# A change to a kernel

A Trainium2 kernel in raw Bass. Each change is traced through the code before it is run; then its result is given, and at the end why.

## The inputs

From the reference program:

~~~python
D_MODEL = 1024
BATCH = 1
SEQ = 256
DEPTH = 2
N_META = 16
CONV_GROUPS = 8
CONV_GROUP_DIM = 64
D_CONV = CONV_GROUPS * CONV_GROUP_DIM
CONV_WIDTH = 3
MLA_HEADS = 8
QK_NOPE = 64
QK_ROPE = 32
V_HEAD = 64
Q_LORA = 256
KV_LORA = 128
D_MLA = MLA_HEADS * V_HEAD
ROPE_BASE = 10000.0
Q_BLOCK = 128
NEG_INF = -1e30
D_FF = 2816
N_BRANCH = 2
ALPHA = (2 * DEPTH) ** 0.25
BETA = (8 * DEPTH) ** -0.25
LN_EPS = 1e-5
RMS_EPS = 1e-6
IN_SPLITS = (D_CONV, D_CONV, D_CONV, Q_LORA, KV_LORA, QK_ROPE, D_MODEL, D_MODEL)
D_IN = sum(IN_SPLITS)
CHUNK = 64
N_BRANCH_2 = 3
POOL_GROUPS = 4
POOL_GW = 128
POOL_W = POOL_GROUPS * POOL_GW
POOL_WINDOWS = (2, 4, 8, 16)
ML_HEADS = 4
ML_DH = 128
ML_W = ML_HEADS * ML_DH
CONV_W = 4
FOX_HEADS = 8
FOX_DH = 64
FOX_W = FOX_HEADS * FOX_DH
N_EXPERTS = 8
TOP_K = 2
D_FF_EXPERT = 3584
MOE_BLOCK = 128
NORM_EPS = 1e-6
IN_SIZES = (POOL_W, ML_W, ML_W, ML_W, ML_W, ML_HEADS, ML_HEADS, FOX_W, FOX_W, FOX_W, FOX_HEADS, N_BRANCH_2 * D_MODEL)
def setup_inputs(seed=0):
    out = dict(first_inputs(seed))
    for name, value in second_inputs(seed + 1).items():
        if name != "x":
            out[name + "_2"] = value
    return out
def setup_inputs(seed=0):
    import zlib
    import numpy as np
    out = dict(_drawn_inputs(seed))
    spreads = {}
    factors = {'mix_b_gate': 8.0,
     'q_norm_g': 8.0,
     'kv_norm_g': 6.786,
     'ml_b_i_2': 64.0,
     'moe_b_router_2': 3.671}
    for name, (base, spread) in spreads.items():
        noise = np.random.default_rng([zlib.crc32(name.encode()), seed]).standard_normal(out[name].shape)
        drawn = base * np.exp(spread * noise) if base else spread * noise
        out[name] = __import__('jax').numpy.asarray(drawn.astype(out[name].dtype))
    for name, factor in factors.items():
        out[name] = (out[name] * factor).astype(out[name].dtype)
    return out
~~~

## The kernel

This version passes the check below. Parts that the changes do not touch are left out, as marked.

~~~python
from contextlib import ExitStack
import numpy as np
import concourse.bass as bass
from concourse import mybir
F32 = mybir.dt.float32
F16 = mybir.dt.float16
U32 = mybir.dt.uint32
I32 = mybir.dt.int32
ALU = mybir.AluOpType
ACT = mybir.ActivationFunctionType
AX = mybir.AxisListType
P = 128
D = 1024
# ... lines 14 to 16 left out
T1 = SEQ + META
T2 = SEQ
DEPTH = 2
FF = 2816
FC = FF // P
FFE = 3584
EC = FFE // P
EXPERTS = 8
HEADS1 = 8
NOPE, ROPE, VH = 64, 32, 64
# ... lines 27 to 37 left out
DOWN_COLS = 256
DOWN_BLOCKS = D // DOWN_COLS
DOWN_GROUPS = 4
class Phase:
    def __init__(self, first, units, size, base, after, gates):
        self.first, self.units, self.size, self.base, self.after, self.gates = first, units, size, base, after, gates
def schedule(rows, first, vec, act, gates, behind):
# ... lines 45 to 47 left out
    for name, units, size, who, outputs, up in rows:
        out[name] = Phase(first + at, units, size, vec if who == "vec" else act, sizes[at + units:at + units + 2], gates)
# ... lines 50 to 52 left out
        gates += outputs if up else 0
    return out, first + at, vec, act, gates
ROWS1 = [
    ("up1", FC, UNIT, "vec", FC, True),
    ("down1", 2 * KC, FC // 2 * P, "vec", KC, False),
# ... lines 58 to 63 left out
    ("up2", FC, UNIT, "vec", FC, True),
    ("down2", 2 * KC, FC // 2 * P, "vec", KC, False),
# ... lines 66 to 75 left out
DENSE2 = [("up", FC, UNIT, "vec", FC, True), ("down", 2 * KC, FC // 2 * P, "vec", KC, False)]
EXPERT2 = [("up", EC, UNIT, "vec", EC, True), ("down", DOWN_BLOCKS * DOWN_GROUPS, EC // DOWN_GROUPS * DOWN_COLS, "vec", 0, False)]
S1, L_UNITS, L_VEC, L_ACT, L_GATES = schedule(ROWS1, 0, 0, 0, 0, [UNIT, UNIT])
# ... lines 79 to 85 left out
V_END0 = S21["branch"].base
# ... lines 87 to 96 left out
def over_units(eng, phase, quads, body, loop=True):
# ... lines 98 to 106 left out
def over_units_ahead(eng, phase, quads, split, take, loop=True):
# ... lines 108 to 126 left out
def allocate(nc, ctx):
    k = Core()
    def sb(name, shape, dt):
        return ctx.enter_context(nc.sbuf_tensor(name, shape, dt))
# ... lines 131 to 139 left out
    ff = sb("ff", [P, EC * T2], F32)
    k.a_hi1 = ff[:, 0:FC * T1 // 2].bitcast(F16).rearrange("p (c t) -> p c t", t=T1)
    k.a_lo1 = ff[:, FC * T1 // 2:FC * T1].bitcast(F16).rearrange("p (c t) -> p c t", t=T1)
    k.a_hi2 = ff[:, 0:EC * T2 // 2].bitcast(F16).rearrange("p (c t) -> p c t", t=T2)
    k.a_lo2 = ff[:, EC * T2 // 2:EC * T2].bitcast(F16).rearrange("p (c t) -> p c t", t=T2)
    k.a_hi3 = ff[:, 0:EC * P // 2].bitcast(F16).rearrange("p (c t) -> p c t", t=P)
    k.a_lo3 = ff[:, EC * P // 2:EC * P].bitcast(F16).rearrange("p (c t) -> p c t", t=P)
# ... lines 147 to 162 left out
    k.d_hi = mix[:, 4 * D:4 * D + DOWN_COLS // 2].bitcast(F16)
    k.d_lo = mix[:, 4 * D + DOWN_COLS // 2:4 * D + DOWN_COLS].bitcast(F16)
    at = 4 * D + DOWN_COLS
# ... lines 166 to 180 left out
    k.pt = ff[:, at:at + 2 * 432].rearrange("p (b t) -> p b t", t=432)
    at += 2 * 432
    k.gm = ff[:, at:at + 2 * T2].rearrange("p (b t) -> p b t", t=T2)
    k.stat = sb("stat", [P, 2, 8], F32)
    k.std = k.sq[:, 6:8, :]
    k.rstd = sb("rstd", [P, 2, T1], F32)
    k.gp = sb("gp", [P, 2, 16], F32)
    k.gx = sb("gx", [P, 2, 16], F32)
    k.ge = sb("ge", [P, 2, 16], F32)
    k.gl = sb("gl", [P, 2, 16], F32)
    k.lf = sb("lf", [P, 2, 12], F32)
    k.cum = sb("cum", [P, 2, 12], F32)
    k.gbias = sb("gbias", [P, DEPTH, 16], F32)
    k.wr = sb("wr", [P, KC, EXPERTS], F32)
    k.rb = sb("rb", [P, EXPERTS], F32)
    k.lg = sb("lg", [P, 2, EXPERTS], F32)
    k.top = sb("top", [P, 2, 8], F32)
    k.topi = sb("topi", [P, 2, 8], U32)
    k.topf = sb("topf", [P, 2, 8], F32)
    k.rt = sb("rt", [P, 2, 8], F32)
    k.ga = sb("ga", [P, 2, EXPERTS], F32)
    k.gb = sb("gb", [P, 2, EXPERTS], F32)
    k.gates = sb("gates", [P, 2, EXPERTS], F32)
# ... lines 204 to 209 stand in the diff
    k.slot_col = sb("slot_col", [P, 1], F32)
    k.ms = sb("ms", [P, 2, 4], F32)
    k.rows = sb("rows", [N1, P], F32)
    k.col = sb("col", [P, N1], F32)
    k.rows2 = sb("rows2", [N2, DEPTH, P], F32)
    k.col2 = sb("col2", [P, DEPTH, N2], F32)
    k.pscale = sb("pscale", [P, DEPTH, 4], F32)
    k.ident = sb("ident", [P, P], F32)
    k.tri = sb("tri", [P, P], F32)
    k.ntri = sb("ntri", [P, 2 * P], F32)
    k.mask = sb("mask", [P, 3 * P], F32)
    k.mean_w = sb("mean_w", [P, P], F32)
    k.ones = sb("ones", [P, P], F32)
    k.cos = sb("cos", [P, T1], F32)
    k.sin = sb("sin", [P, T1], F32)
    k.rot = sb("rot", [P, ROPE], F32)
    k.place = sb("place", [ROPE, 2, QK], F32)
    k.icnt = sb("icnt", [P, 4, 16], F32)
    k.eidx = sb("eidx", [P, EXPERTS], F32)
    k.eps = sb("eps", [P, 3], F32)
    k.ps = ctx.enter_context(nc.psum_tensor("ps", [P, 8, 512], F32))
    k.loaded = [sem(f"loaded{j}") for j in range(SLOTS)]
    k.fox_loaded = [sem(f"fox_loaded{j}") for j in range(SLOTS)]
# ... lines 233 to 235 left out
    k.vec_evac = sem("vec_evac")
    k.act_evac = sem("act_evac")
    k.silu_ready = sem("silu_ready")
    k.ff_ready = sem("ff_ready")
# ... lines 240 to 307 left out
    k.down_hi_ready = sem("down_hi_ready")
# ... lines 309 to 327 left out
def sp_program(sp, k, i, out):
# ... lines 329 to 336 left out
    def chunks(w, c0, c, n0, n):
        return w[c0 * P:(c0 + c) * P, :][:, bass.ds(n0, n)].rearrange("(c p) n -> p c n", p=P)
    def up(phase, q, w_gate, w_up, gate0, up0):
        def unit(trip, j, g, q):
            u = (trip * SLOTS + j) * P
            slot(g, q, (KC, P), chunks(w_gate, 0, KC, u + gate0, P), (KC, P), chunks(w_up, 0, KC, u + up0, P))
        over_units(sp, phase, q, unit)
    def down(phase, q, w, fc):
        half, part = fc // 2, fc // 4
        cut = [(0, part), (part, half - part)]
        def unit(trip, j, g, q):
            m = (trip * 2 + j // 2) * P
            at = (j % 2) * half
            (a0, an), (b0, bn) = cut
            slot(g, q, (an, P), chunks(w, at + a0, an, m, P), (bn, P), chunks(w, at + b0, bn, m, P))
        over_units(sp, phase, q, unit)
    def wide(phase, q, w, col):
        def unit(trip, j, g, q):
            c = col(trip, j)
            slot(g, q, (KC // 2, 256), chunks(w, 0, KC // 2, c, 256), (KC // 2, 256), chunks(w, KC // 2, KC // 2, c, 256))
# ... lines 357 to 359 left out
    with sp.Fori(0, DEPTH) as l:
        q = l * (L_UNITS // SLOTS)
        up(S1["up1"], q, i["ffn1_w_up"][l], i["ffn1_w_up"][l], 0, FF)
        down(S1["down1"], q, i["ffn1_w_down"][l], FC)
# ... lines 364 to 366 left out
        for u in range(16):
            c0 = u * 256 if u < 8 else 1952 + (u - 8) * 256
            slot(win.first + u % SLOTS, q + u // SLOTS, (KC // 2, 256), chunks(w_in, 0, KC // 2, c0, 256),
                 (KC // 2, 256), chunks(w_in, KC // 2, KC // 2, c0, 256))
        for u in range(2):
            n = 4 * QK
            slot(S1["uq"].first + u, q, (1, n), chunks(i["w_uq"][l], 0, 1, u * n, n), (1, n), chunks(i["w_uq"][l], 1, 1, u * n, n))
# ... lines 374 to 376 left out
        def branch(trip, j, g, q):
            m = (trip * SLOTS + j) * P
            slot(g, q, (4, P), chunks(i["w_br_conv"][l], 0, 4, m, P), (4, P), chunks(i["w_br_mla"][l], 0, 4, m, P))
        over_units(sp, S1["branch"], q, branch)
        wide(S1["wo"], q, i["w_o"][l], over)
        up(S1["up2"], q, i["ffn2_w_up"][l], i["ffn2_w_up"][l], 0, FF)
        down(S1["down2"], q, i["ffn2_w_down"][l], FC)
    for l in range(DEPTH):
# ... lines 385 to 388 left out
        slot(g, 0, (KC, 8), chunks(w_in, 0, KC, 2560, 8), (KC, 8), chunks(w_in, 0, KC, 4104, 8))
# ... lines 390 to 395 left out
        def branch2(trip, j, g, q):
            m = (trip * SLOTS + j) * P
            slot(g, q, (4, P), chunks(i["w_br_pool_2"][l], 0, 4, m, P), (4, P), chunks(i["w_br_ml_2"][l], 0, 4, m, P))
            dst = k.w32[:, g % SLOTS, 8 * P:12 * P].rearrange("p (c n) -> p c n", n=P)
            sp.dma_start(dst, chunks(i["w_br_fox_2"][l], 0, 4, m, P)).then_inc(k.fox_loaded[g % SLOTS], 16)
        over_units(sp, s["branch"], 0, branch2)
        wide(s["wout"], 0, i["w_out_2"][l], lambda t, j: (t * SLOTS + j) * 256)
        if l == 0:
            up(s["up"], 0, i["ff_w_gate_2"][0], i["ff_w_up_2"][0], 0, 0)
            down(s["down"], 0, i["ff_w_down_2"][0], FC)
    def moe_round(r):
        with sp.Fori(0, EXPERTS) as e:
            q = (e + r * EXPERTS) * (E_UNITS // SLOTS)
            up(SE["up"], q, i["moe_w_gate_2"][0][e], i["moe_w_up_2"][0][e], 0, 0)
            w = i["moe_w_down_2"][0][e]
            n = EC // DOWN_GROUPS
            def unit(trip, j, g, q):
                c, col = n * j, trip * DOWN_COLS
                slot(g, q, (n // 2, DOWN_COLS), chunks(w, c, n // 2, col, DOWN_COLS),
                     (n - n // 2, DOWN_COLS), chunks(w, c + n // 2, n - n // 2, col, DOWN_COLS))
            over_units(sp, SE["down"], q, unit)
# ... lines 417 to 421 left out
def act_program(act, k, i, out):
    def split(g, q, size):
# ... lines 424 to 430 left out
        act.activation(k.w_hi[:, s, 0:size], k.w32[:, s, 0:size], ACT.Copy, scale=WS).then_inc(k.hi_ready, 1)
    def unit_used(g, q):
        act.wait_ge(k.unit_done, q * SLOTS + (g + 1 + SLOTS))
    def up(phase, q, vec0, gates0, t):
        def take(trip, j, g, q):
            o = trip * SLOTS + j
            unit_used(g, q)
            act.wait_ge(k.vec_evac, vec0 + o + (phase.base + 1))
            act.activation(k.silu[:, j % 2, 0:t], k.ps[:, 2 * (j % 2), 0:t], ACT.Silu, scale=UNW).then_inc(k.silu_ready, 1)
# ... lines 440 to 442 left out
    def layer_norm(n):
# ... lines 444 to 448 left out
        act.activation(k.x_hi[:, :, :], k.h[:, :, :], ACT.Copy).then_inc(k.x_hi_ready, 1)
    def rms_norm(n, to_parts=True):
# ... lines 451 to 453 left out
        if to_parts:
            act.wait_ge(k.h_ready, 3 * DEPTH + n + 1)
            act.activation(k.x_hi[:, :, 0:T2], k.sq[:, :, 0:T2], ACT.Copy).then_inc(k.x_hi_ready, 1)
    def heads(items0, heads0, blocks, heads, exp, last_rows):
        nb = len(blocks)
        items = heads * nb
        def copy(h):
# ... lines 461 to 463 left out
            if last_rows:
                act.activation(k.pt[:, h % 2, 0:416], k.ps[:, 6 + h % 2, 0:416], ACT.Copy)
                act.activation(k.pt[0:last_rows, h % 2, 416:432], k.ps[0:last_rows, 6 + h % 2, 416:432], ACT.Copy).then_inc(k.pt_ready, 1)
            else:
                act.activation(k.pt[:, h % 2, 0:384], k.ps[:, 6 + h % 2, 0:384], ACT.Copy).then_inc(k.pt_ready, 1)
# ... lines 469 to 506 left out
    for c in range(KC):
        act.wait_ge(k.turned, c + 1)
        act.activation(k.h[:, c, :], k.ps[:, 4 + c % 4, 0:T1], ACT.Copy).then_inc(k.turned_out, 1)
    act.drain()
    act.activation(k.x_hi[:, :, :], k.h[:, :, :], ACT.Copy).then_inc(k.x_hi_ready, 1)
    act.wait_ge(k.cols2_turned, 1)
    for l in range(DEPTH):
        cp = act.activation(k.col2[:, l, :], k.ps[:, 6, l * N2:(l + 1) * N2], ACT.Copy)
# ... lines 515 to 517 left out
    with act.Fori(0, DEPTH) as l:
        q, vec0, act0, gates0 = l * (L_UNITS // SLOTS), l * L_VEC, l * L_ACT, l * L_GATES
# ... lines 520 to 527 left out
        up(S1["up1"], q, vec0, gates0 + S1["up1"].gates, T1)
        ahead_only(S1["down1"], q)
        act.wait_ge(k.vec_turned, l + 2)
        act.activation(k.col[:, :], k.ps[:, 6, 0:N1], ACT.Copy).then_inc(k.vec_ready, 1)
        act.drain()
        layer_norm(l * 3)
        def take_win(u, g, q):
            unit_used(g, q)
            b = 2 * (u % 2)
            if u < 8:
                act.activation(k.mix1[:, 2 * u:2 * u + 2, :], k.ps[:, b:b + 2, 0:T1], ACT.Copy, scale=UNW).then_inc(k.act_evac, 1)
            else:
                for c in range(2):
                    n = 2 * (u - 8) + c
                    a = act.activation(k.mix1[:, 16 + n, :], k.ps[:, b + c, 0:T1], ACT.Sigmoid, scale=UNW,
# ... lines 543 to 552 left out
        act.activation(k.std[:, 0, :], k.ps[:, 4, 0:T1], ACT.Sqrt, bias=k.eps[:, 1:2], scale=float(D) / 256)
        act.activation(k.std[:, 1, :], k.ps[:, 5, 0:T1], ACT.Sqrt, bias=k.eps[:, 1:2], scale=float(D) / 128).then_inc(k.lat_std, 1)
        act.wait_ge(k.lat_normed, l + 1)
        act.activation(k.y_hi[:, 2, 0:3, :], k.sq[:, 3:6, :], ACT.Copy).then_inc(k.lat_hi, 1)
# ... lines 557 to 559 left out
        for u, (name, n_out) in enumerate((("uq", 2), ("uq", 2), ("uk", 4), ("uv", 3))):
            g = S1["uq"].first + u
            split(g + AHEAD, q, later[u])
            for o in range(n_out):
# ... lines 564 to 569 left out
                if name == "uq":
                    h = 4 * u + 2 * o
                    a = act.activation(k.qf[0:QK, h:h + 2, :], k.ps[0:QK, b:b + 2, 0:T1], ACT.Copy, scale=UNW)
                elif name == "uk":
                    a = act.activation(k.kf[0:NOPE, 2 * o:2 * o + 2, :], k.ps[0:NOPE, b:b + 2, 0:T1], ACT.Copy, scale=UNW)
                else:
                    n = QB1[o][1]
                    a = act.activation(k.vt1[0:n, o, :], k.ps[0:n, b, :], ACT.Copy, scale=UNW)
                a.then_inc(k.act_evac, 1)
        heads(l * 24, l * 8, QB1, HEADS1, softmax_exp, META)
        for c in range(4):
            act.wait_ge(k.heads_summed, l * 8 + 2 * c + 2)
            act.activation(k.y_hi[:, 1, c, :], k.ps[:, c, 0:T1], ACT.Copy).then_inc(k.y_hi_ready, 1)
# ... lines 583 to 585 left out
        up(S1["up2"], q, vec0, gates0 + S1["up2"].gates, T1)
        ahead_only(S1["down2"], q)
        layer_norm(l * 3 + 2)
    for l in range(DEPTH):
# ... lines 590 to 592 left out
        else:
            act.wait_ge(k.vec_evac, V_LAYER1 + 2)
        rms_norm(2 * l)
        def take_values(trip, j, g, q):
            unit_used(g, q)
            b = 2 * (j % 2)
            act.activation(k.vtok[:, :, 256 * j:256 * j + 256], k.ps[:, b:b + 2, 0:256], ACT.Copy, scale=UNW).then_inc(k.act_evac, 1)
        over_units_ahead(act, s["values"], 0, split, take_values)
        def take_small(trip, j, g, q):
            unit_used(g, q)
            act.activation(k.gp[:, :, :], k.ps[:, 0:2, 0:16], ACT.Copy, scale=UNW).then_inc(k.act_evac, 1)
        over_units_ahead(act, s["small"], 0, split, take_small)
        def take_plain(trip, j, g, q):
# ... lines 606 to 608 left out
            act.activation(k.mix2[:, bass.ds(c, 2), :], k.ps[:, b:b + 2, 0:T2], ACT.Copy, scale=UNW).then_inc(k.act_evac, 1)
# ... lines 610 to 613 left out
        act.activation(k.gl[:, :, :], k.ge[:, :, :], ACT.Exp, scale=-1.0)
        act.drain()
        act.activation(k.ge[:, :, :], k.gl[:, :, :], ACT.Ln, bias=1.0).then_inc(k.gate_ln, 1)
        def take_gated(trip, j, g, q):
# ... lines 618 to 620 left out
            act.activation(k.mix2[:, bass.ds(c, 2), :], k.ps[:, b:b + 2, 0:T2], ACT.Sigmoid, scale=UNW).then_inc(k.act_evac, 1)
# ... lines 622 to 627 left out
        for o in range(2):
            for c in range(2):
                n = 2 * o + c
                a = act.activation(k.pa[:, n, 0:T2], k.ps[:, 2 * o + c, 0:T2], ACT.Copy, scale=k.pscale[:, l, n:n + 1])
# ... lines 632 to 635 left out
        act.wait_ge(k.heads_summed, h0 + ML_HEADS)
        act.activation(k.sq[:, 0:4, 0:T2], k.ps[:, 0:4, 0:T2], ACT.Square).then_inc(k.ml_squared, 1)
        act.wait_ge(k.ml_mean, l + 1)
        act.activation(k.sq[:, 4:8, 0:T2], k.ps[:, 4:6, :].rearrange("p b (h t) -> p (b h) t", t=T2), ACT.Sqrt, bias=k.eps[:, 1:2],
                       scale=float(D) / P).then_inc(k.ml_std, 1)
        act.wait_ge(k.ml_ready, l + 1)
        act.activation(k.y_hi[:, 1, :, 0:T2], k.sq[:, 0:4, 0:T2], ACT.Copy).then_inc(k.ml_hi, 1)
        heads(i0 + 8, h0 + ML_HEADS, QB2, FOX_HEADS, softmax_exp, 0)
        for c in range(4):
            act.wait_ge(k.heads_summed, h0 + ML_HEADS + 2 * c + 2)
            act.activation(k.y_hi[:, 2, c, 0:T2], k.ps[:, c, 0:T2], ACT.Copy).then_inc(k.y_hi_ready, 1)
        ahead_only(s["branch"], 0)
        ahead_only(s["wout"], 0)
        act.wait_ge(k.vec_evac, s["wout"].base + 4 + 2)
        rms_norm(2 * l + 1, to_parts=l == 0)
        if l == 0:
            up(s["up"], 0, 0, s["up"].gates, T2)
            ahead_only(s["down"], 0)
    act.dma_start(k.final_g, i["final_norm_g_2"].rearrange("(a n) -> a n", a=1).broadcast_to([P, D])).then_inc(k.final_g_loaded, 16)
    act.wait_ge(k.xt_turned, 1)
    act.activation(k.xt_hi[:, :, :], k.ps[:, 0:4, :].rearrange("p (b c) n -> p b (c n)", b=2), ACT.Copy).then_inc(k.xt_hi_ready, 1)
    act.wait_ge(k.lg_ready, 1)
    act.activation(k.rt[:, :, 1], k.rt[:, :, 0], ACT.Exp).then_inc(k.lg_exped, 1)
# ... lines 659 to 671 stand in the diff
            expert(r, e, SE)
        expert(r, EXPERTS - 1, SE_LAST)
    moe_round(0)
    act.wait_ge(k.more_ready, 1)
    more = act.value_load(k.more[0:1, 0:1], min_val=0, max_val=1)
    with act.If(more > 0):
        q1 = EXPERTS * (E_UNITS // SLOTS)
        split(E_FIRST, q1, UNIT)
        split(E_FIRST + 1, q1, UNIT)
        moe_round(1)
    act.wait_ge(k.all_added, 1)
    y = k.ps[:, 4:8, :].rearrange("p (b c) n -> p b (c n)", b=2)
    for b in range(2):
        act.activation(k.squares[:, b, :], y[:, b, :], ACT.Square, accum_out=k.ms[:, b, 0:1])
    act.drain()
    act.activation(k.ms[:, :, 1], k.ms[:, :, 0], ACT.Sqrt, bias=k.eps[:, 1:2], scale=1.0 / D).then_inc(k.final_std, 1)
    for b in range(2):
        act.wait_ge(k.row_ready, b + 1)
        act.dma_start(out[0, b * P:(b + 1) * P, :], k.out_rows[:, b, :]).then_inc(k.stored, 16)
    act.wait_ge(k.stored, 32)
def vec_program(vec, k, i, out):
    def split(g, q, size):
        s = g % SLOTS
# ... lines 695 to 701 left out
    def up(phase, q, gates0, t, factor):
        def take(trip, j, g, q):
            o, b = trip * SLOTS + j, j % 2
            vec.wait_ge(k.silu_ready, gates0 + o + (phase.gates + 1))
            vec.wait_ge(k.ff_ready, gates0 + o + (phase.gates + 1))
            vec.scalar_tensor_tensor(k.prod[:, b, 0:t], k.silu[:, b, 0:t], factor * UNW, k.ps[:, 2 * b + 1, 0:t],
                                     ALU.mult, ALU.mult).then_inc(k.vec_evac, 1)
        over_units_ahead(vec, phase, q, split, take)
    def down(phase, q, add):
        def take(trip, j, g, q):
            if (j % 2) == 1:
                unit_used(g, q)
                add(trip * 2 + j // 2, k.ps[:, 2 * (j // 2), :])
        over_units_ahead(vec, phase, q, split, take)
    def add_scaled(m, acc):
        vec.scalar_tensor_tensor(k.h[:, bass.ds(m, 1), :], k.h[:, bass.ds(m, 1), :], WS * ALPHA, acc[:, 0:T1].unsqueeze(1),
                                 ALU.mult, ALU.add).then_inc(k.vec_evac, 1)
    def add_plain(m, acc):
        x = k.h[:, bass.ds(m, 1), META:T1]
        vec.scalar_tensor_tensor(x, acc[:, 0:T2].unsqueeze(1), UNW, x, ALU.mult, ALU.add).then_inc(k.vec_evac, 1)
# ... lines 722 to 777 left out
    vec.sem_inc(k.vec_evac, 2)
    vec.sem_inc(k.vec_turned, 1)
    vec.sem_inc(k.act_evac, 2)
    vec.sem_inc(k.ff_ready, 2)
# ... lines 782 to 788 left out
    with vec.Fori(0, DEPTH) as l:
        q, gates0 = l * (L_UNITS // SLOTS), l * L_GATES
        up(S1["up1"], q, gates0, T1, 0.5)
        down(S1["down1"], q, add_scaled)
# ... lines 793 to 815 left out
        vec.wait_ge(k.act_evac, l * L_ACT + (S1["uq"].base + 4 + 2))
# ... lines 817 to 829 left out
        def take_branch(trip, j, g, q):
            m, b = trip * SLOTS + j, 2 * (j % 2)
            unit_used(g, q)
            vec.scalar_tensor_tensor(k.tmp[:, 0:1, :], k.ps[:, b:b + 1, 0:T1], UNW, k.mix1[:, bass.ds(m + 16, 1), :], ALU.mult, ALU.mult)
            vec.scalar_tensor_tensor(k.tmp[:, 1:2, :], k.ps[:, b + 1:b + 2, 0:T1], UNW, k.mix1[:, bass.ds(m + 24, 1), :],
                                     ALU.mult, ALU.mult).then_inc(k.vec_evac, 1)
# ... lines 836 to 838 left out
            vec.tensor_copy(k.x_hi[:, bass.ds(m, 1), :], k.tmp[:, 2:3, :])
            vec.drain()
            vec.tensor_tensor(k.x_lo[:, bass.ds(m, 1), :], k.tmp[:, 2:3, :], k.x_hi[:, bass.ds(m, 1), :], ALU.subtract).then_inc(k.merged_ready, 1)
        over_units_ahead(vec, S1["branch"], q, split, take_branch)
        def take_wo(trip, j, g, q):
            c, b = (trip * SLOTS + j) * 2, 2 * (j % 2)
            unit_used(g, q)
            h = k.h[:, bass.ds(c, 2), :]
            vec.scalar_tensor_tensor(h, h, WS * ALPHA, k.ps[:, b:b + 2, 0:T1], ALU.mult, ALU.add).then_inc(k.vec_evac, 1)
# ... lines 848 to 850 left out
        up(S1["up2"], q, gates0, T1, 0.5)
        down(S1["down2"], q, add_scaled)
        vec.drain()
        layer_norm(l * 3 + 2, C1["ln_g"] + 2 * KC, C1["ln_b"] + 2 * KC)
    for l in range(DEPTH):
# ... lines 856 to 860 left out
        vec.wait_ge(k.act_evac, s["small"].base + 1 + 2)
# ... lines 862 to 908 left out
        vec.wait_ge(k.act_evac, s["group"].base + 2 + 2)
# ... lines 910 to 916 left out
        def take_branch2(trip, j, g, q):
            m, b = trip * SLOTS + j, 2 * (j % 2)
            unit_used(g, q)
            for n in range(3):
                a = vec.scalar_tensor_tensor(k.tmp[:, n:n + 1, 0:T2], k.ps[:, b + n // 2:b + n // 2 + 1, 256 * (n % 2):256 * (n % 2) + 256], UNW,
                                             k.mix2[:, bass.ds(m + (24 + 8 * n), 1), :], ALU.mult, ALU.mult)
            a.then_inc(k.vec_evac, 1)
# ... lines 924 to 928 left out
            vec.tensor_copy(k.x_hi[:, bass.ds(m, 1), 0:T2], k.prod[:, 1:2, 0:T2])
            vec.drain()
            vec.tensor_tensor(k.x_lo[:, bass.ds(m, 1), 0:T2], k.prod[:, 1:2, 0:T2], k.x_hi[:, bass.ds(m, 1), 0:T2], ALU.subtract).then_inc(k.merged_ready, 1)
        over_units_ahead(vec, s["branch"], 0, split, take_branch2)
        def take_wout(trip, j, g, q):
            c, b = (trip * SLOTS + j) * 2, 2 * (j % 2)
            unit_used(g, q)
            x = k.h[:, bass.ds(c, 2), META:T1]
            vec.scalar_tensor_tensor(x, k.ps[:, b:b + 2, 0:T2], UNW, x, ALU.mult, ALU.add).then_inc(k.vec_evac, 1)
# ... lines 938 to 940 left out
        if l == 0:
            up(s["up"], 0, 0, T2, 1.0)
            down(s["down"], 0, add_plain)
# ... lines 944 to 972 left out
    for b in range(2):
        vec.scalar_tensor_tensor(k.gates[:, b, :], k.gb[:, b, :], k.rt[:, b, 4:5], k.ga[:, b, :], ALU.mult, ALU.add)
# ... lines 975 to 977 left out
    vec.tensor_tensor(k.xt_lo[:, :, :], k.ps[:, 0:4, :].rearrange("p (b c) n -> p b (c n)", b=2), k.xt_hi[:, :, :], ALU.subtract).then_inc(k.xt_ready, 1)
    def dispatch(r):
        spread = k.ps[:, 0:4, :].rearrange("p b (e t) -> p (b e) t", t=T2)
        vec.wait_ge(k.sel_spread, r + 1)
        if r == 0:
            vec.tensor_reduce(k.most[:, :], spread, AX.XY, ALU.max)
            vec.drain()
            vec.tensor_scalar(k.more[:, :], k.most[:, :], float(P), None, ALU.is_gt).then_inc(k.more_ready, 1)
        vec.tensor_scalar(k.to_token[:, :, :], spread, -float(P * r), k.slot_col[:, 0:1], ALU.add, ALU.is_equal).then_inc(k.choice_ready, 1)
        for b in range(2):
            for e in range(EXPERTS):
                vec.tensor_scalar(k.to_slot[:, b, e, :], k.slots[:, :], float(P * r), k.sel[:, b, e:e + 1], ALU.add, ALU.is_equal)
        vec.wait_ge(k.gate_spread, r + 1)
        for e in range(EXPERTS):
            a = vec.scalar_tensor_tensor(k.squares[:, 0, e * P:e * P + T2 // 2].bitcast(F16), k.to_token[:, e, :], UNW, spread[:, e, :],
                                         ALU.mult, ALU.mult, accum_out=k.slot_gate[:, e:e + 1])
        a.then_inc(k.slots_ready, 1)
    def expert(r, e, sched):
        n = e + r * EXPERTS
        q = n * (E_UNITS // SLOTS)
        vec.wait_ge(k.xe_hi_ready, n + 1)
        vec.tensor_copy(k.x_lo[:, :, 0:P], k.ps[:, 2:4, :].rearrange("p b (c s) -> p (b c) s", s=P)).then_inc(k.xe_ready, 1)
        up(sched["up"], q, n * EC, P, 1.0)
# ... lines 1001 to 1007 stand in the diff
        dispatch(r)
        with vec.Fori(0, EXPERTS - 1) as e:
            expert(r, e, SE)
        expert(r, EXPERTS - 1, SE_LAST)
    moe_round(0)
    more = vec.value_load(k.more[0:1, 0:1], min_val=0, max_val=1)
    with vec.If(more > 0):
        q1 = EXPERTS * (E_UNITS // SLOTS)
        split(E_FIRST, q1, UNIT)
        split(E_FIRST + 1, q1, UNIT)
        moe_round(1)
    vec.wait_ge(k.final_g_loaded, 16)
    vec.wait_ge(k.final_std, 1)
    vec.reciprocal(k.ms[:, :, 2], k.ms[:, :, 1])
    vec.drain()
    y = k.ps[:, 4:8, :].rearrange("p (b c) n -> p b (c n)", b=2)
    for b in range(2):
        vec.scalar_tensor_tensor(k.out_rows[:, b, :], y[:, b, :], k.ms[:, b, 2:3], k.final_g, ALU.mult, ALU.mult).then_inc(k.row_ready, 1)
def pool_program(pool, k, i, out):
    def up(phase, vec0, t, a_hi, a_lo):
        def take(trip, j, g, q):
            o, b = trip * SLOTS + j, j % 2
            pool.wait_ge(k.vec_evac, vec0 + o + (phase.base + 2 + 1))
            pool.sem_inc(k.pool_steps, 1)
            pool.tensor_copy(a_hi[:, bass.ds(o, 1), :], k.prod[:, b:b + 1, 0:t])
            pool.drain()
            pool.tensor_tensor(a_lo[:, bass.ds(o, 1), :], k.prod[:, b:b + 1, 0:t], a_hi[:, bass.ds(o, 1), :], ALU.subtract).then_inc(k.ff_ready, 1)
# ... lines 1035 to 1038 left out
    with pool.Fori(0, DEPTH) as l:
        up(S1["up1"], l * L_VEC, T1, k.a_hi1, k.a_lo1)
        pool.wait_ge(k.act_evac, l * L_ACT + (S1["win"].base + 6 + 2))
# ... lines 1042 to 1057 left out
        up(S1["up2"], l * L_VEC, T1, k.a_hi1, k.a_lo1)
    for l in range(DEPTH):
        s = S20 if l == 0 else S21
        pool.wait_ge(k.act_evac, s["plain"].base + 10 + 2)
# ... lines 1062 to 1101 left out
        if l == 0:
            up(s["up"], 0, T2, k.a_hi2, k.a_lo2)
    def moe_round(r):
        with pool.Fori(0, EXPERTS) as e:
            up(SE["up"], (e + r * EXPERTS) * EC, P, k.a_hi3, k.a_lo3)
# ... lines 1107 to 1111 left out
def pe_program(pe, k, i, out):
    def parts(acc, w_hi, w_lo, x_hi, x_lo, first, last):
        pe.matmul(acc, w_hi, x_hi, start=first, stop=False)
        pe.matmul(acc, w_hi, x_lo, start=False, stop=False)
        return pe.matmul(acc, w_lo, x_hi, start=False, stop=last)
    def chain(acc, s, tiles, x_hi, x_lo, first=True, last=True):
        for n, (c, m, kc) in enumerate(tiles):
            a = parts(acc, k.w_hi[:, s, c:c + m], k.w_lo[:, s, c:c + m], x_hi[:, kc, :], x_lo[:, kc, :],
                      first and n == 0, last and n == len(tiles) - 1)
        return a
    def stand_alone():
        pe.sem_inc(k.pe_steps, 1)
    def weights(g, q):
        pe.wait_ge(k.parts_ready, q * SLOTS + (g + 1 + SLOTS))
    def all_out(vec, act):
        pe.wait_ge(k.vec_evac, vec)
        pe.wait_ge(k.act_evac, act)
    def up(phase, q, vec0, x_hi, x_lo, t):
        def unit(trip, j, g, q):
            s, b = g % SLOTS, 2 * (j % 2)
            weights(g, q)
            pe.wait_ge(k.vec_evac, vec0 + (trip * SLOTS + j) + (phase.base + 1))
            for n in range(2):
# ... lines 1135 to 1145 stand in the diff
                  first=not second, last=bool(second)).then_inc(k.unit_done, 1)
        over_units(pe, phase, q, unit)
    def wide(phase, q, evac, evac0, x_hi, x_lo, t):
        def unit(trip, j, g, q):
            s, b = g % SLOTS, 2 * (j % 2)
            weights(g, q)
            pe.wait_ge(evac, evac0 + (trip * SLOTS + j) + (phase.base + 1))
            for n in range(2):
                a = chain(k.ps[:, b + n, 0:t], s, [(kc * 256 + n * P, P, kc) for kc in range(KC)], x_hi, x_lo)
            a.then_inc(k.unit_done, 1)
        over_units(pe, phase, q, unit)
    def layer_norm(n, vec):
        pe.wait_ge(k.vec_evac, vec)
        for c in range(KC):
            a = pe.matmul(k.ps[:, 4, 0:T1], k.mean_w[:, :], k.h[:, c, :], start=c == 0, stop=c == KC - 1)
        a.then_inc(k.ln_mean, 1)
        pe.wait_ge(k.ln_squared, n + 1)
        for c in range(KC):
            a = pe.matmul(k.ps[:, 5, 0:T1], k.mean_w[:, :], k.sq[:, c, :], start=c == 0, stop=c == KC - 1)
        a.then_inc(k.ln_var, 1)
    def rms_norm(n):
        pe.wait_ge(k.rms_squared, n + 1)
        for c in range(KC):
            a = pe.matmul(k.ps[:, 4, 0:T2], k.mean_w[:, :], k.sq[:, c, 0:T2], start=c == 0, stop=c == KC - 1)
        a.then_inc(k.rms_mean, 1)
    def heads(items0, heads0, qb, kb, heads, score, value, acc, free):
        nb = len(qb)
        items = heads * nb
        def turn(n):
# ... lines 1175 to 1179 left out
            if queries < P:
                stand_alone()
# ... lines 1182 to 1185 left out
        def sum_values(h):
            pe.wait_ge(k.pt_ready, heads0 + h + 1)
            total = qb[-1][0] + qb[-1][1]
            for n, (k0, col, width, q0) in enumerate(kb):
                a = pe.matmul(acc(h, q0, total), value(h, n, width), k.pt[0:width, h % 2, col:col + total - q0],
# ... lines 1191 to 1199 left out
            if n + 2 < items:
                score_next(n + 2)
            turn(n)
            if n >= nb + 1 and (n - nb - 1) % nb == 0:
                sum_values((n - nb - 1) // nb)
        sum_values(heads - 1)
    pe.wait_ge(k.const_loaded, 16 * N_CONST)
    pe.wait_ge(k.consts_set, 1)
    pe.wait_ge(k.tokens_loaded, 32)
    for c in range(KC):
        if c >= 4:
            pe.wait_ge(k.turned_out, c - 3)
        for b, (at, n) in enumerate(((0, META), (META, P), (META + P, P))):
            a = pe.transpose(k.ps[:, 4 + c % 4, at:at + n], k.tokens[0:n, b, c * P:(c + 1) * P], k.ident[0:n, 0:n])
        a.then_inc(k.turned, 1)
    pe.wait_ge(k.rows2_loaded, 16 * 6)
    pe.wait_ge(k.turned_out, KC)
    for l in range(DEPTH):
        a = pe.transpose(k.ps[:, 6, l * N2:(l + 1) * N2], k.rows2[:, l, :], k.ident[0:N2, 0:N2])
    a.then_inc(k.cols2_turned, 1)
    pe.wait_ge(k.cols2_ready, 1)
    with pe.Fori(0, DEPTH) as l:
        q, vec0, act0, gates0 = l * (L_UNITS // SLOTS), l * L_VEC, l * L_ACT, l * L_GATES
# ... lines 1223 to 1232 stand in the diff
        pe.wait_ge(k.x_ready, l * 3 + 2)
        stand_alone()
        wide(S1["win"], q, k.act_evac, act0, k.x_hi, k.x_lo, T1)
        pe.wait_ge(k.lat_squared, l + 1)
        pe.matmul(k.ps[:, 4, 0:T1], k.mean_w[:, :], k.sq[:, 0, :], start=True, stop=False)
        pe.matmul(k.ps[:, 4, 0:T1], k.mean_w[:, :], k.sq[:, 1, :], start=False, stop=True)
        pe.matmul(k.ps[:, 5, 0:T1], k.mean_w[:, :], k.sq[:, 2, :], start=True, stop=True).then_inc(k.lat_mean, 1)
        for n in range(2):
            a = pe.matmul(k.ps[0:QK, 6 + n, 0:T1], k.place[:, n, :], k.mix1[0:ROPE, 15, :], start=True, stop=True)
        a.then_inc(k.kr_placed, 1)
        pe.wait_ge(k.lat_ready, l + 1)
        x_hi, x_lo = k.y_hi[:, 2], k.y_lo[:, 2]
        o = 0
        def acc_free(o):
            pe.wait_ge(k.act_evac, act0 + (S1["uq"].base + o + 1))
        for u in range(2):
            g = S1["uq"].first + u
            weights(g, q)
            for pair in range(2):
                acc_free(o)
                for n in range(2):
                    c = (2 * pair + n) * QK
                    a = chain(k.ps[0:QK, 2 * (o % 2) + n, 0:T1], g % SLOTS, [(kc * 4 * QK + c, QK, kc) for kc in range(2)], x_hi, x_lo)
# ... lines 1256 to 1268 left out
        for b, (first, n, _) in enumerate(QB1):
            acc_free(o)
            acc, t = k.ps[0:n, 2 * (o % 2), :], slice(first, first + n)
            pe.matmul(acc, x_hi[:, 2, t], k.w_hi[:, s, 0:512], start=True, stop=False)
            pe.matmul(acc, x_lo[:, 2, t], k.w_hi[:, s, 0:512], start=False, stop=False)
            a = pe.matmul(acc, x_hi[:, 2, t], k.w_lo[:, s, 0:512], start=False, stop=True)
            a.then_inc(k.unit_done if b == 2 else k.latent_out, 1)
            o += 1
        pe.wait_ge(k.act_evac, act0 + (S1["uq"].base + 4 + 2))
        pe.wait_ge(k.k_full, l + 1)
        r = slice(NOPE, QK)
        for n in range(2):
            if n:
                pe.wait_ge(k.q_rot_used, l * 2 + 1)
            stand_alone()
            for h in range(4):
                a = pe.matmul(k.ps[r, 4 + h, 0:T1], k.rot[r, :], k.qf[r, 4 * n + h, :], start=True, stop=True)
            a.then_inc(k.q_turned, 1)
        pe.wait_ge(k.q_full, l + 1)
        all_out(vec0 + (S1["branch"].base + 2), act0 + (S1["uv"].base + 3 + 2))
        def mla_score(h, j, b, first, queries, keys):
            return pe.matmul(k.ps[0:queries, 4 + b, 0:keys], k.qf[0:QK, h, first:first + queries], k.kf[0:QK, h, 0:keys], start=True, stop=True)
        heads(l * 24, l * 8, QB1, KB1, HEADS1, mla_score,
              lambda h, n, width: k.vt1[0:width, n, h * VH:(h + 1) * VH],
              lambda h, q0, total: k.ps[VH * (h % 2):VH * (h % 2) + VH, h // 2, q0:total], k.masked)
        pe.wait_ge(k.y_ready, l + 1)
        pe.wait_ge(k.conv_ready, l + 1)
        stand_alone()
        def branch(trip, j, g, q):
            s, b = g % SLOTS, 2 * (j % 2)
            weights(g, q)
            pe.wait_ge(k.vec_evac, vec0 + (trip * SLOTS + j) + (S1["branch"].base + 1))
            for n in range(2):
                a = chain(k.ps[:, b + n, 0:T1], s, [(n * 512 + c * P, P, c) for c in range(4)], k.y_hi[:, n], k.y_lo[:, n])
            a.then_inc(k.unit_done, 1)
        over_units(pe, S1["branch"], q, branch)
        pe.wait_ge(k.merged_ready, l * KC + KC)
        stand_alone()
        wide(S1["wo"], q, k.vec_evac, vec0, k.x_hi, k.x_lo, T1)
        layer_norm(l * 3 + 1, vec0 + (S1["wo"].base + 4 + 2))
# ... lines 1309 to 1317 stand in the diff
        s = S20 if l == 0 else S21
        rms_norm(2 * l)
        pe.wait_ge(k.x_ready, 3 * DEPTH + 2 * l + 2)
        all_out((DEPTH * L_VEC if l == 0 else V_LAYER1) + 2, s["values"].base + 2)
        def values(trip, j, g, q):
            st, b = g % SLOTS, 2 * (j % 2)
            weights(g, q)
            pe.wait_ge(k.act_evac, s["values"].base + j + 1)
            for t in range(2):
                for kc in range(KC):
                    a = parts_turned(k.ps[:, b + t, 0:256], st, kc * 256, 256, kc, t, kc == 0, kc == KC - 1)
            a.then_inc(k.unit_done, 1)
        def parts_turned(acc, st, c, n, kc, t, first, last):
            tok = slice(t * P, (t + 1) * P)
            pe.matmul(acc, k.x_hi[:, kc, tok], k.w_hi[:, st, c:c + n], start=first, stop=False)
            pe.matmul(acc, k.x_lo[:, kc, tok], k.w_hi[:, st, c:c + n], start=False, stop=False)
            return pe.matmul(acc, k.x_hi[:, kc, tok], k.w_lo[:, st, c:c + n], start=False, stop=last)
        over_units(pe, s["values"], 0, values)
        g = s["small"].first
        weights(g, 0)
        pe.wait_ge(k.act_evac, s["small"].base + 2)
        for t in range(2):
            for half in range(2):
                for kc in range(KC):
                    a = parts_turned(k.ps[:, t, 8 * half:8 * half + 8], g % SLOTS, half * KC * 8 + kc * 8, 8, kc, t, kc == 0, kc == KC - 1)
        a.then_inc(k.unit_done, 1)
        pe.wait_ge(k.act_evac, s["plain"].base + 2)
# ... lines 1345 to 1353 left out
        all_out(s["branch"].base + 2, s["group"].base + 2)
# ... lines 1355 to 1359 left out
        all_out(s["branch"].base + 2, s["group"].base + 2 + 2)
# ... lines 1361 to 1379 left out
              lambda h, q0, total: k.ps[:, h, q0:total], k.probs_ready)
        pe.wait_ge(k.ml_squared, l + 1)
        for h in range(ML_HEADS):
            a = pe.matmul(k.ps[:, 4 + h // 2, (h % 2) * T2:(h % 2) * T2 + T2], k.mean_w[:, :], k.sq[:, h, 0:T2], start=True, stop=True)
        a.then_inc(k.ml_mean, 1)
        pe.wait_ge(k.ml_ready, l + 1)
        heads(i0 + 2 * ML_HEADS, h0 + ML_HEADS, QB2, KB2, FOX_HEADS, fox_score,
              lambda h, n, width: k.vtok[:, n, 512 + h * FOX_DH:512 + (h + 1) * FOX_DH],
              lambda h, q0, total: k.ps[FOX_DH * (h % 2):FOX_DH * (h % 2) + FOX_DH, h // 2, q0:total], k.masked)
        pe.wait_ge(k.y_ready, DEPTH + l + 1)
        pe.wait_ge(k.ml_parts, l + 1)
        def branch2(trip, j, g, q):
            st, b = g % SLOTS, 2 * (j % 2)
            weights(g, q)
            pe.wait_ge(k.vec_evac, (trip * SLOTS + j) + (s["branch"].base + 1))
            for n in range(3):
                a = chain(k.ps[:, b + n // 2, 256 * (n % 2):256 * (n % 2) + 256], st, [(n * 512 + c * P, P, c) for c in range(4)],
                          k.y_hi[:, n, :, 0:T2], k.y_lo[:, n, :, 0:T2])
            a.then_inc(k.unit_done, 1)
        over_units(pe, s["branch"], 0, branch2)
        pe.wait_ge(k.merged_ready, (DEPTH + l) * KC + KC)
        wide(s["wout"], 0, k.vec_evac, 0, x_hi, x_lo, T2)
        rms_norm(2 * l + 1)
# ... lines 1403 to 1410 stand in the diff
            a = pe.matmul(k.ps[:, 4, t * EXPERTS:(t + 1) * EXPERTS], k.sq[:, c, t * P:(t + 1) * P], k.wr[:, c, :], start=c == 0, stop=c == KC - 1)
    a.then_inc(k.routed, 1)
    for t in range(2):
        for c in range(KC):
            a = pe.transpose(k.ps[:, 2 * t + c // 4, (c % 4) * P:(c % 4 + 1) * P], k.sq[:, c, t * P:(t + 1) * P], k.ident[:, :])
    a.then_inc(k.xt_turned, 1)
    pe.wait_ge(k.member_ready, 1)
    pe.matmul(k.ps[:, 5, 0:EXPERTS], k.tri[:, :], k.member[:, 0, :], start=True, stop=True)
    pe.matmul(k.ps[:, 5, EXPERTS:2 * EXPERTS], k.ones[:, :], k.member[:, 0, :], start=True, stop=False)
    pe.matmul(k.ps[:, 5, EXPERTS:2 * EXPERTS], k.tri[:, :], k.member[:, 1, :], start=False, stop=True).then_inc(k.rank_summed, 1)
    pe.wait_ge(k.sel_ready, 1)
    pe.wait_ge(k.zeros_set, 1)
    for b in range(4):
        pe.matmul(k.ps[:, 4 + b, :], k.zeros[:, 0:P], k.zeros, start=True, stop=False)
    for t in range(2):
        for c in range(KC):
            pe.matmul(k.ps[:, 4 + 2 * t + c // 4, (c % 4) * P:(c % 4 + 1) * P], k.h[:, c, META + t * P:META + (t + 1) * P], k.ident[:, :],
                      start=False, stop=False)
    pe.wait_ge(k.xt_ready, 1)
    def spread_columns(x):
        for e in range(EXPERTS):
            for t in range(2):
                a = pe.matmul(k.ps[:, e // 2, (e % 2) * T2 + t * P:(e % 2) * T2 + (t + 1) * P],
                              x[:, t, e:e + 1].broadcast_to([P, P]), k.ident[:, :], start=True, stop=True)
        return a
    y = k.ps[:, 4:8, :].rearrange("p b n -> p (b n)")
    def expert(r, e, sched):
        n = e + r * EXPERTS
        q = n * (E_UNITS // SLOTS)
        for part, x in enumerate((k.xt_hi, k.xt_lo)):
            for c in range(KC):
                for t in range(2):
                    a = pe.matmul(k.ps[:, 2 * part + c // 4, (c % 4) * P:(c % 4 + 1) * P], x[:, t, c * P:(c + 1) * P],
                                  k.to_slot[:, t, bass.ds(e, 1), :], start=t == 0, stop=t == 1)
        a.then_inc(k.gathered, 1)
# ... lines 1446 to 1458 stand in the diff
                pe.matmul(acc, k.a_lo3[:, ff, :], k.w_hi[:, s, w], start=False, stop=False)
                a = pe.matmul(acc, k.a_hi3[:, ff, :], k.w_lo[:, s, w], start=False, stop=ff == EC - 1)
            a.then_inc(k.unit_done, 1)
            if trip and j == 0:
                add_block(trip - 1)
        def add_block(block):
            pe.wait_ge(k.down_ready, n * DOWN_BLOCKS + block + 1)
            for t in range(2):
                for x in (k.d_hi, k.d_lo):
                    pe.matmul(y[:, block * DOWN_COLS + t * D:(block + 1) * DOWN_COLS + t * D],
                              k.to_token[:, bass.ds(e, 1), t * P:(t + 1) * P].rearrange("p a t -> p (a t)"), x, start=False, stop=False)
        over_units(pe, sched["down"], q, unit, loop=False)
        add_block(DOWN_BLOCKS - 1)
    def moe_round(r):
        spread_columns(k.sel).then_inc(k.sel_spread, 1)
        pe.wait_ge(k.choice_ready, r + 1)
        spread_columns(k.gates).then_inc(k.gate_spread, 1)
        pe.wait_ge(k.slots_ready, r + 1)
        with pe.Fori(0, EXPERTS - 1) as e:
            expert(r, e, SE)
        expert(r, EXPERTS - 1, SE_LAST)
    moe_round(0)
    pe.wait_ge(k.more_ready, 1)
# ... lines 1482 to 1506 left out
def constants():
# ... lines 1508 to 1510 left out
    half = ROPE // 2
    rot = np.zeros((P, ROPE), np.float32)
    place = np.zeros((ROPE, 2, QK), np.float32)
    for m in range(half):
        rot[NOPE + m + half, m], rot[NOPE + m, m + half] = -1.0, 1.0
        place[m + half, 1, NOPE + m], place[m, 1, NOPE + m + half] = -1.0, 1.0
# ... lines 1517 to 1544 left out
~~~

## The check

Each version is built for the chip and then run in the instruction-level simulator with its race detector on. The run must end, and the outputs must be finite and agree with the reference within bounds. A version can fail by a data race, a semaphore race, a deadlock, NaN or inf, wrong values, a read of memory that it has not written, or a refusal by the build. The simulator fills memory that was never written with NaN and refuses most reads of bytes that still belong to an earlier tile.

## Change 1, to the kernel above

~~~diff
--- before.py
+++ after.py
@@ -204,6 +204,7 @@
     k.member = sb("member", [P, 2, EXPERTS], F32)
     k.sel = sb("sel", [P, 2, EXPERTS], F32)
     k.slot_gate = sb("slot_gate", [P, EXPERTS], F32)
+    k.gate_now = sb("gate_now", [P, 1], F32)
     k.most = sb("most", [P, 1], F32)
     k.more = sb("more", [P, 1], I32)
     k.slots = sb("slots", [P, P], F32)
@@ -659,13 +660,14 @@
     def expert(r, e, sched):
         n = e + r * EXPERTS
         q = n * (E_UNITS // SLOTS)
+        act.activation(k.gate_now[:, :], k.slot_gate[:, bass.ds(e, 1)], ACT.Copy)
         act.wait_ge(k.gathered, n + 1)
         act.activation(k.x_hi[:, :, 0:P], k.ps[:, 0:2, :].rearrange("p b (c s) -> p (b c) s", s=P), ACT.Copy).then_inc(k.xe_hi_ready, 1)
         up(sched["up"], q, n * EC, None, P)
         def take_block(trip, j, g, q):
             if j == DOWN_GROUPS - 1:
                 unit_used(g, q)
-                act.activation(k.d_hi, k.ps[:, 2 + trip % 2, 0:DOWN_COLS], ACT.Copy, scale=k.slot_gate[:, bass.ds(e, 1)]).then_inc(k.down_hi_ready, 1)
+                act.activation(k.d_hi, k.ps[:, trip % 2, 0:DOWN_COLS], ACT.Copy, scale=k.gate_now[:, 0:1]).then_inc(k.down_hi_ready, 1)
         over_units_ahead(act, sched["down"], q, split, take_block, loop=False)
     def moe_round(r):
         with act.Fori(0, EXPERTS - 1) as e:
@@ -1001,7 +1003,7 @@
         def take_block(trip, j, g, q):
             if j == DOWN_GROUPS - 1:
                 vec.wait_ge(k.down_hi_ready, n * DOWN_BLOCKS + trip + 1)
-                vec.scalar_tensor_tensor(k.d_lo, k.ps[:, 2 + trip % 2, 0:DOWN_COLS], k.slot_gate[:, bass.ds(e, 1)], k.d_hi,
+                vec.scalar_tensor_tensor(k.d_lo, k.ps[:, trip % 2, 0:DOWN_COLS], k.slot_gate[:, bass.ds(e, 1)], k.d_hi,
                                          ALU.mult, ALU.subtract).then_inc(k.down_ready, 1)
         over_units_ahead(vec, sched["down"], q, split, take_block, loop=False)
     def moe_round(r):
@@ -1135,11 +1137,12 @@
                 a = chain(k.ps[:, b + n, 0:t], s, [(n * D + kc * P, P, kc) for kc in range(KC)], x_hi, x_lo)
             a.then_inc(k.unit_done, 1)
         over_units(pe, phase, q, unit)
-    def down(phase, q, vec0, a_hi, a_lo, t, fc):
+    def down(phase, q, vec0, gates, a_hi, a_lo, t, fc):
         half = fc // 2
         def unit(trip, j, g, q):
             second = j % 2
             weights(g, q)
+            pe.wait_ge(k.ff_ready, gates + (2 + (1 + second) * half))
             if not second:
                 pe.wait_ge(k.vec_evac, vec0 + (trip * 2 + j // 2) + (phase.base + 1))
             chain(k.ps[:, 2 * (j // 2), 0:t], g % SLOTS, [(c * P, P, second * half + c) for c in range(half)], a_hi, a_lo,
@@ -1223,10 +1226,7 @@
         pe.wait_ge(k.x_ready, l * 3 + 1)
         stand_alone()
         up(S1["up1"], q, vec0, k.x_hi, k.x_lo, T1)
-        pe.wait_ge(k.ff_ready, gates0 + FC + 2)
-        all_out(vec0 + (S1["down1"].base + 2), act0 + 2)
-        stand_alone()
-        down(S1["down1"], q, vec0, k.a_hi1, k.a_lo1, T1, FC)
+        down(S1["down1"], q, vec0, gates0, k.a_hi1, k.a_lo1, T1, FC)
         pe.wait_ge(k.vec_loaded, l * 96 + 96)
         pe.transpose(k.ps[:, 6, 0:N1], k.rows[:, :], k.ident[0:N1, 0:N1]).then_inc(k.vec_turned, 1)
         layer_norm(l * 3, vec0 + (S1["down1"].base + KC + 2))
@@ -1309,9 +1309,7 @@
         pe.wait_ge(k.x_ready, l * 3 + 3)
         stand_alone()
         up(S1["up2"], q, vec0, k.x_hi, k.x_lo, T1)
-        pe.wait_ge(k.ff_ready, gates0 + 2 * FC + 2)
-        stand_alone()
-        down(S1["down2"], q, vec0, k.a_hi1, k.a_lo1, T1, FC)
+        down(S1["down2"], q, vec0, gates0 + FC, k.a_hi1, k.a_lo1, T1, FC)
         layer_norm(l * 3 + 2, vec0 + (S1["down2"].base + KC + 2))
     x_hi, x_lo = k.x_hi[:, :, 0:T2], k.x_lo[:, :, 0:T2]
     for l in range(DEPTH):
@@ -1403,8 +1401,7 @@
         if l == 0:
             pe.wait_ge(k.x_ready, 3 * DEPTH + 2 * l + 3)
             up(s["up"], 0, 0, x_hi, x_lo, T2)
-            pe.wait_ge(k.ff_ready, s["up"].gates + FC + 2)
-            down(s["down"], 0, 0, k.a_hi2, k.a_lo2, T2, FC)
+            down(s["down"], 0, 0, s["up"].gates, k.a_hi2, k.a_lo2, T2, FC)
     pe.wait_ge(k.h_ready, 3 * DEPTH + 2 * DEPTH)
     for t in range(2):
         for c in range(KC):
@@ -1446,13 +1443,15 @@
         pe.wait_ge(k.xe_ready, n + 1)
         stand_alone()
         up(sched["up"], q, n * EC, k.x_hi[:, :, 0:P], k.x_lo[:, :, 0:P], P)
-        pe.wait_ge(k.ff_ready, n * EC + (sched["up"].gates + EC + 2))
-        stand_alone()
         chunks = EC // DOWN_GROUPS
         def unit(trip, j, g, q):
             s = g % SLOTS
             weights(g, q)
-            acc = k.ps[:, 2 + trip % 2, 0:DOWN_COLS]
+            if trip == 0:
+                pe.wait_ge(k.ff_ready, n * EC + (sched["up"].gates + 2 + (j + 1) * chunks))
+            if trip < 2 and j == 0:
+                pe.wait_ge(k.vec_evac, n * EC + (sched["down"].base + 1))
+            acc = k.ps[:, trip % 2, 0:DOWN_COLS]
             for c in range(chunks):
                 ff, w = j * chunks + c, slice(c * DOWN_COLS, (c + 1) * DOWN_COLS)
                 pe.matmul(acc, k.a_hi3[:, ff, :], k.w_hi[:, s, w], start=ff == 0, stop=False)
~~~

### Trace

**Step 1. Hunks in order.**
- Allocation adds `gate_now`, SBUF `[P, 1]` F32, 4 bytes per partition.
- ACT `expert` adds a Copy from `slot_gate[:, e]` to `gate_now` before its `gathered` wait. The `d_hi` source moves from banks 2/3 to banks 0/1, and its scale becomes `gate_now`.
- VEC `expert` reads banks 0/1 for `d_lo`.
- PE `down` gains `gates` and waits on `ff_ready` in every unit.
- For down1, the `ff_ready` wait, `all_out` and `stand_alone` go.
- For down2, the `ff_ready` wait and `stand_alone` go.
- Dense layer 2 loses its `ff_ready` wait.
- PE `expert` loses its full `ff_ready` wait and `stand_alone`. It gains quarter waits, adds a `vec_evac` wait, and accumulates in banks 0/1.

**Step 2. Who writes `gate_now`, and are its operands legal?** The new Copy writes it, under that name, before the scale read. Both tensors are F32 in SBUF with 128 partitions, and a `[P,1]` pointer scale is an ordinary ScalarE operand. `gate_now` itself takes 4 bytes per partition. The Trainium skill's VectorE page warns that a ScalarE accumulator output used as the next operation's scale can be stale without a semaphore. Here the x_hi activation and 28 Silu activations stand between. There are also waits on PE work that depends on `xe_hi_ready`, which the later activation on the same queue increments. The pair is not adjacent.

**Step 3. Dense down, first trip.** FC is 22, so `half` is 11. For j=0, `second` is 0 and the wait is `gates + 2 + 11`. VEC starts `ff_ready` at 2 and Pool adds one after each `a_lo` chunk, so value 13 covers chunks 0..10, exactly `range(half)`. For j=1 the value is 24, covering chunks 11..21. At j=2 the required value is 13 again, already passed. Pool drains between `a_hi` and `a_lo`, and the increment sits on `a_lo`. The operands are covered.

**Step 4. Are the dense banks free?** Up unit 20 uses banks 0/1 and unit 21 uses banks 2/3. Down base is up base + 22. The j=0 wait is `base + 1`; with the initial 2, this means 21 outputs have been evacuated, through unit 20. Bank 0 is free. The j=2 wait is `base + 2`, meaning 22 outputs, so bank 2 is free. On trip 1, j=0 asks `base + 3`, which needs the addition of output 0 and frees bank 0 again. The last trip follows the same offsets. The removed `all_out` asked for all 22 outputs; the per-unit waits replace the needed parts. Its ACT half asked `act0 + 2`, the count at loop entry, and down uses no bank that this count newly frees.

**Step 5. Does removing `stand_alone` leave a hole?** It only increments `pe_steps`, and no printed wait uses that semaphore. A dense unit with `second` 0 now has three waits before its matmul. Whether the builder limits adjacent waits is not shown by the printed code. Layer 2's passing call also places the `ff_ready` wait before `weights` and `vec_evac`, though possibly outside a loop. This remains unsettled.

**Step 6. Expert down, trip 0.** EC is 28 and `chunks` is 7. The waits are `up.gates + n*28 + 9, 16, 23, 30` for j=0..3. They cover Pool chunks 0..6, 0..13, 0..20 and 0..27. The matmuls at j=0 read `ff` 0..6 and at j=3 read 21..27. Later trips reuse these activations, so they need no new wait. The data order is complete.

**Step 7. Are banks 0 and 1 free?** Unit 26 uses banks 0/1 and unit 27 uses banks 2/3. The wait `n*EC + down.base + 1` means 27 evacuations, through unit 26. VEC reads follow `silu_ready`, so both reads of banks 0/1 are over. VEC may still read bank 3 for unit 27 while PE writes bank 0; these are different banks. Trip 1 uses bank 1, likewise free.

**Step 8. Bank reuse in down.** At trip 1, j=0, PE runs `add_block(0)` and waits `down_ready >= 4n + 1`. That increment is on `d_lo`, after VEC waited for `down_hi_ready`, so ACT and VEC have both finished bank 0. Trip 2 may write bank 0. Before trip 3 writes bank 1, `add_block(1)` at trip 2 has run. `add_block(3)` precedes the next gather into banks 0..3. No collision appears.

**Step 9. Could the shorter waits deadlock?** PE waits on Pool chunks that depend on VEC `vec_evac`, which depends on PE up units already issued. `unit_done` for them precedes down. No PE wait demands a down result before its unit. No cycle is visible.

**Step 10. Who orders the new ACT read of `slot_gate`?** VEC writes it in `dispatch` through `accum_out=k.slot_gate[:, e:e + 1]`, then `a.then_inc(k.slots_ready, 1)`. PE waits `slots_ready >= r + 1`, gathers, and increments `gathered`. Earlier, ACT's use as scale stood behind `act.wait_ge(k.gathered, n + 1)` and was ordered through that chain. The new line stands before that wait.

For r=0, e=0, ACT has waited on `lg_ready >= 1`, done the Exp that increments `lg_exped`, and entered `moe_round(0)`. The diff shows its `Fori` immediately after the definition, with no `slots_ready` wait. VEC must still form gates and `xt_lo`, wait for PE's spreads and form `to_slot` before writing column 0. Nothing orders the read with that write.

**Step 11. Other iterations.** At e=1 ACT has already passed `gathered >= 1`, which implies all eight columns. Through e=7 the read is ordered. In round 1, n=8, the read again precedes `gathered >= 9`, while VEC's `dispatch(1)` rewrites `slot_gate`. The `more_ready` wait came from `dispatch(0)` and cannot order it.

**Step 12. What does the first read find?** The printed lines have no earlier writer of `slot_gate`. ACT depends only on the Exp and arrives before a long VEC sequence, so it very likely reads NaN fill. The same event can therefore appear as an unwritten read, but its cause is an unordered ACT read against a VEC write on every schedule.

**Step 13. Forecast.** The down bank move and partial waits hold under their counts. The wait packing from step 5 is uncertain. The hoisted `slot_gate` read is certain and has no closing line. The race detector should name this pair before final outputs are compared; an immediate report of the NaN fill is the main alternative.

Verdict before the run: it fails with a data race (chance of passing: 4 in 100).

### Result

The version read memory that it had not written, or went out of bounds.

~~~text
RuntimeError: Attempt to read data for sbuf tensor slot_gate (id: 42) accessed memory that's uninitialized
~~~

## Trying a fix

Steps 10 to 12 found this: `slot_gate` (id 42) in the message is the source of the hoisted Copy into `gate_now`. The Copy must follow `act.wait_ge(k.gathered, n + 1)`, which covers both rounds; a drain then settles `gate_now` before its use as scale.

~~~diff
--- before.py
+++ after.py
@@ -661,6 +661,7 @@
         n = e + r * EXPERTS
         q = n * (E_UNITS // SLOTS)
+        act.wait_ge(k.gathered, n + 1)
         act.activation(k.gate_now[:, :], k.slot_gate[:, bass.ds(e, 1)], ACT.Copy)
-        act.wait_ge(k.gathered, n + 1)
+        act.drain()
         act.activation(k.x_hi[:, :, 0:P], k.ps[:, 0:2, :].rearrange("p b (c s) -> p (b c) s", s=P), ACT.Copy).then_inc(k.xe_hi_ready, 1)
         up(sched["up"], q, n * EC, None, P)
~~~

`gathered` follows `slots_ready`, so all eight columns are written before the Copy in either round. The drain completes `gate_now`; its next overwrite follows PE's wait on `down_ready`, hence the old scale reads. No semaphore count or space total changes. The build accepted the packed waits, and the bank and quarter counts hold by steps 6 to 8. The remaining risk is an expert down fault that the early stop hid. Chance of passing: 88 in 100.

The patched version passed the check.

The run confirms that the fault is gone and that the moved banks and quarter waits pass with it; the patched version was not run on a chip. The patch cures the fault. It gives up the Copy's start before `gathered`, and its drain holds `x_hi` behind the Copy. No run tested the drain alone, and none shows whether the second round was entered.

## Why change 1 failed

The deciding rule comes from the code's semaphores: before the change, ScalarE's use of `slot_gate` as scale stood behind `act.wait_ge(k.gathered, n + 1)` and the later waits of the same expert, which order it behind VectorE's `accum_out` write. The hoisted Copy stood before all of them, and for the first expert of a round no earlier wait gave that order. The Trainium skill's overview page says engines synchronize only through semaphores, so a chip could also read stale bytes and scale expert 0's rows wrongly (not run).

The trace in hindsight. Steps 10 to 12 found the cause. Step 13 chose the wrong report: "The race detector should name this pair before final outputs are compared". The stated check also refuses a read of unwritten memory, and step 12 had the Copy very likely arriving first with no earlier printed writer. That pointed to an uninitialized read, which step 13 kept only as the alternative.

Step 12's "on every schedule" covers the missing order, not which access comes first.

Step 2 closed the `gate_now` write against its later reads by distance, "The pair is not adjacent", and by waits on PE work behind `xe_hi_ready`, whose increment sits on the later `x_hi` activation. The patched version puts `act.drain()` after the moved Copy; no run shows the failing version faulting on that pair.

Step 5 left the stacked waits unsettled. The patched version keeps them unchanged and passed the simulator.

To carry over. When a read is added or moved above a wait, check whether something that still comes before it orders it behind the other engine's write. If nothing does, the bytes have no earlier writer and the read is likely to run first, expect this checker to report an uninitialized read.
